# A change to a kernel

A Trainium2 kernel in raw Bass. Each change is traced through the code before it is run; then its result is given, and at the end why.

## The inputs

From the reference program:

~~~python
D_MODEL = 1024
BATCH = 1
SEQ = 512
DEPTH = 1
N_META = 16
EPS = 1e-6
DA_HEADS = 4
DA_HEAD_DIM = 64
DA_V_DIM = 2 * DA_HEAD_DIM
DA_WIDTH = DA_HEADS * DA_V_DIM
ROPE_THETA = 500000.0
ROPE_DIM = DA_HEAD_DIM // 4
Q_BLOCK = 128
GLA_HEADS = 4
GLA_DK = 64
GLA_DV = 128
GLA_WIDTH = GLA_HEADS * GLA_DV
GLA_GATE_RANK = 16
GLA_TAU = 16.0
GLA_CHUNK = 64
MIX_WIDTH = DA_WIDTH + GLA_WIDTH
IN_SIZES = (DA_HEADS * 2 * DA_HEAD_DIM, DA_HEADS * 2 * DA_HEAD_DIM, DA_WIDTH, GLA_HEADS * GLA_DK, GLA_HEADS * GLA_DK, GLA_WIDTH, GLA_WIDTH, GLA_GATE_RANK, GLA_GATE_RANK)
IN_WIDTH = sum(IN_SIZES)
PEER_HEADS = 8
PEER_NKEYS = 128
PEER_EXPERTS = PEER_NKEYS * PEER_NKEYS
PEER_KEY_DIM = 128
PEER_TOPK = 16
PEER_BLOCK = 256
POOL_WINDOWS = (2, 4, 8, 16)
POOL_GROUPS = len(POOL_WINDOWS)
POOL_WIDTH = D_MODEL
POOL_GROUP = POOL_WIDTH // POOL_GROUPS
SGU_CHUNK = 128
SGU_WIDTH = D_MODEL
SGU_HEADS = 8
SGU_HEAD_DIM = SGU_WIDTH // SGU_HEADS
N_BRANCHES = 2
D_FF = 2816
CONV_WIDTH = 3
def setup_inputs(seed=0):
    out = dict(first_inputs(seed))
    for name, value in second_inputs(seed + 1).items():
        if name != "x":
            out[name + "_2"] = value
    return out
def setup_inputs(seed=0):
    import zlib
    import numpy as np
    out = dict(_drawn_inputs(seed))
    spreads = {}
    factors = {'da_subln_w': 9.078,
     'gla_gate_b_f': 2.71,
     'gla_gate_b_b': 2.886,
     'gla_norm_w': 12.014,
     'final_norm_w': 7.257,
     'pool_scale_2': 8.485,
     'sgu_norm_2': 30.489,
     'b_spatial_2': 10.177,
     'conv_b_2': 4.41,
     'ple_norm_2': 200.0,
     'ln2_w': 12.604,
     'ffn_norm_2': 3.987}
    for name, (base, spread) in spreads.items():
        noise = np.random.default_rng([zlib.crc32(name.encode()), seed]).standard_normal(out[name].shape)
        drawn = base * np.exp(spread * noise) if base else spread * noise
        out[name] = jnp.asarray(drawn.astype(out[name].dtype))
    for name, factor in factors.items():
        out[name] = (out[name] * factor).astype(out[name].dtype)
    return out
~~~

## The kernel

This version passes the check below. Parts that the changes do not touch are left out, as marked.

~~~python
from contextlib import ExitStack
import concourse.bass as bass
import numpy as np
from concourse import mybir
P = 128
D = 1024
KC = D // P
T = 512
TT = T // P
M = 16
TM = T + M
HEADS = 4
DH = 64
ROPE = 8
LEVELS = (1, 2, 4, 8, 16, 32, 64, 128, 256)
NLEV = len(LEVELS)
SMALL = [s for s in LEVELS if s < P]
PH = 8
# ... lines 19 to 25 left out
WS = 64.0
GS = 16.0
ISW = 1.0 / WS
SLOTS = 4
N_Q, N_K, N_V, N_GV, N_GQ, N_GK, N_GR = 0, 4, 8, 12, 16, 18, 20
N_WO = 24
N_PQ = 32
# ... lines 33 to 90 left out
def build(nc, io, out):
# ... lines 92 to 94 left out
    with ctx:
        def sem(name):
            return ctx.enter_context(nc.semaphore(name))
        WORDS = 53200
        arena = ctx.enter_context(nc.sbuf_tensor("arena", [P, WORDS], f32))
        psum = ctx.enter_context(nc.psum_tensor("psum", [P, 8 * 512], f32))
# ... lines 101 to 111 left out
        def bank(b, n=512, off=0):
            return psum[:, b * 512 + off:b * 512 + off + n]
# ... lines 114 to 119 left out
        strip8 = base.take(P + 120)
# ... lines 121 to 127 left out
        small = base.take(64)
        ring = base.at
        wraw = v3(base.take(SLOTS * D), SLOTS)
# ... lines 131 to 134 left out
        xh = v3(base.take(KC * TM, f16), KC)
        xl = v3(base.take(KC * TM, f16), KC)
# ... lines 137 to 150 left out
        rtmp = v3(r.take(2 * T), 2)
        gv = v3(r.take(5 * T), 5)
        gq = v3(r.take(HEADS * T), HEADS)
        gk = v3(r.take(HEADS * TM), HEADS)
        sgr = v3(r.take(HEADS * T), HEADS)
        z32 = Region(r.at).take(TM)
        gT = v3(arena[:, r.at:r.at + 5 * T], 5)
# ... lines 158 to 162 left out
        gstd = v3(r.take(2 * P), 2)
        assert r.at <= FREE + HEADS * (T + TM)
        r = Region(ring)
        kt8, qt8 = (r.take((NLEV - 1) * T) for _ in range(2))
# ... lines 167 to 175 left out
        gTh, gTl = (v3(r.take(5 * T, f16), 5) for _ in range(2))
# ... lines 177 to 179 left out
        A = [v3(a[:, 0:TT * T], TT) for a in A_at]
# ... lines 181 to 275 left out
        slab_in = [sem(f"slab_in{i}") for i in range(SLOTS)]
        high_cut, low_cut, slab_done = sem("high_cut"), sem("low_cut"), sem("slab_done")
# ... lines 278 to 280 left out
        wz_cut = sem("wz_cut")
        dve_step, act_step, pool_step = sem("dve_step"), sem("act_step"), sem("pool_step")
        def slot(n):
            return n % SLOTS
# ... lines 285 to 307 left out
        class Norm:
# ... lines 309 to 324 left out
            def act(self, act, meanwhile=lambda: None):
                act.wait_ge(ss_done, self.i + 1)
                nc.scalar.activation(self.std, bank(self.b, TM if self.meta else P), ACT.Sqrt, bias=EPSC,
                                     scale=1.0 / D).then_inc(std_done, 1)
# ... lines 329 to 367 left out
            def dve(self, dve, dst=None, done=None):
# ... lines 369 to 376 left out
                for c in range(KC + 1):
# ... lines 378 to 383 left out
                    if c and self.cut:
                        dve.wait_ge(xh_done, self.nth * KC + c)
                        nc.vector.tensor_tensor(xl[:, c - 1, 0:self.cols], self.sq[:, c - 1, 0:self.cols],
                                                xh[:, c - 1, 0:self.cols], ALU.subtract).then_inc(xl_done, 1)
            def wait_cut(self, pe, c=KC - 1):
                pe.wait_ge(xl_done, self.nth * KC + c + 1)
# ... lines 390 to 396 stand in the diff
        zs = small[:, 12:16]
        rzs = small[:, 16:24]
        vss = small[:, 24:32]
        vrs = small[:, 32:40]
        PSC = small[:, 56:64]
# ... lines 402 to 405 left out
        def cut_high(act, g, s):
            act.wait_ge(slab_in[s], g * 16 + 16)
            wait(act, slab_done, g * SLOTS + (s + 1 - SLOTS))
            nc.scalar.activation(wh[:, s, :], wraw[:, s, :], ACT.Copy, scale=WS).then_inc(high_cut, 1)
        def cut_high_scaled(act, g, s):
            act.wait_ge(slab_in[s], g * 16 + 16)
            wait(act, slab_done, g * SLOTS + (s + 1 - SLOTS))
            nc.scalar.activation(wh[:, s, :], wraw[:, s, :], ACT.Copy, scale=WS).then_inc(slab_read, 1)
            act.wait_ge(slab_read, g * SLOTS + (s + 1 - LOW_POOL))
            nc.scalar.activation(wraw[:, s, :], wraw[:, s, :], ACT.Copy, scale=WS).then_inc(high_cut, 1)
        def cut_low(dve, g, s):
            dve.wait_ge(high_cut, g * SLOTS + (s + 1))
            nc.vector.scalar_tensor_tensor(out=wl[:, s, :], in0=wraw[:, s, :], scalar=WS, in1=wh[:, s, :],
                                           op0=ALU.mult, op1=ALU.subtract).then_inc(low_cut, 1)
        def cut_low_scaled(pool, g, s):
            pool.wait_ge(high_cut, g * SLOTS + (s + 1))
            nc.gpsimd.tensor_tensor(wl[:, s, :], wraw[:, s, :], wh[:, s, :], ALU.subtract).then_inc(low_cut, 1)
# ... lines 423 to 425 left out
            def upto(self, n):
                while self.n <= min(n, N_END - 1):
                    self.cut(self.eng, self.n // SLOTS, slot(self.n))
                    self.n += 1
# ... lines 430 to 432 left out
        def parts(ps, a_h, a_l, b_h, b_l, first, last):
            nc.tensor.matmul(ps, a_h, b_h, start=first, stop=False)
            nc.tensor.matmul(ps, a_h, b_l, start=False, stop=False)
            return nc.tensor.matmul(ps, a_l, b_h, start=False, stop=last)
        def chunk_pair(pe, n, banks, norm):
            for i in range(2):
                pe.wait_ge(low_cut, n + i + 1)
            for c in range(KC):
                norm.wait_cut(pe, c)
                for i in range(2):
                    last = parts(banks[i], *wslab(slot(n + i), c), xh[:, c, 0:T], xl[:, c, 0:T], c == 0, c == KC - 1)
                    if c == KC - 1:
# ... lines 445 to 452 stand in the diff
            sh = xh if sh is None else sh
            slo = xl if slo is None else slo
            pe.wait_ge(low_cut, n + 1)
            for c in range(kc) if half is None else range(half * kc // 2, (half + 1) * kc // 2):
                if norm is not None:
                    norm.wait_cut(pe, c)
                a = wslab(sl, c)
                last = parts(ps, *a, sh[:, c, 0:cols], slo[:, c, 0:cols], c == 0, c == kc - 1)
                if meta is not None:
                    last = parts(meta, *a, sh[:, c, T:TM], slo[:, c, T:TM], c == 0, c == kc - 1)
            if half != 0:
                last.then_inc(slab_done, 1)
        proj_out = sem("proj_out")
        rope_in, rope_mul, rope_out = sem("rope_in"), sem("rope_mul"), sem("rope_out")
        values_out = sem("values_out")
        z_done, z_out, gate_mm, gate_act, gate_out = (
            sem("z_done"), sem("z_out"), sem("gate_mm"), sem("gate_act"), sem("gate_out"))
        gate_cut = sem("gate_cut")
        sig_out, silu_out = sem("sig_out"), sem("silu_out")
# ... lines 472 to 475 left out
        osq_out, oss_done, ostd_out, oinv_out, oinv_spread, mixl_out = (
            sem("osq_out"), sem("oss_done"), sem("ostd_out"), sem("oinv_out"), sem("oinv_spread"),
            sem("mixl_out"))
        e_in, e_exp, kt_out, qt_out, lev_done, lev_out, lev_copied = (
            sem("e_in"), sem("e_exp"), sem("kt_out"), sem("qt_out"), sem("lev_done"),
            sem("lev_out"), sem("lev_copied"))
        em_in, em_exp, ktm_out, wide_done, wide_out, gav_done, gav_out = (
            sem("em_in"), sem("em_exp"), sem("ktm_out"), sem("wide_done"), sem("wide_out"), sem("gav_done"),
            sem("gav_out"))
        res_out = sem("res_out")
        NL = len(LEVELS)
        NS = len(SMALL)
        META = NL
        LEVEL_ORDER = (NS - 1, *range(NS - 1), NS, NS + 1)
# ... lines 490 to 495 stand in the diff
        def step(h, li):
            return h * NSTEP + STEPS.index(li)
        keys_in, pq_out, s_done, s_out, head_done, gsub_out, gexp_out = (
# ... lines 499 to 531 left out
        def expo(n, rows=P):
# ... lines 533 to 535 left out
        def need_level_free(eng, h, li):
            if li <= NS:
                eng.wait_ge(lev_done, (h - 1) * len(UNITS) + UNITS.index(li) + 1)
            else:
                eng.wait_ge(wide_done, h)
        def decayed(eng, do, h, li, src, dst, side, done):
            s = LEVELS[li]
            e = E[nth(h, li) % len(E)]
            eng.wait_ge(e_exp, step(h, li) + 1)
            if h >= 1:
                need_level_free(eng, h, li)
            for half in range(2):
                rows = slice(DH * half, DH * (half + 1))
                sd = side ^ half
                do.tensor_tensor(blocks(dst[li][rows, :], s, sd), blocks(src[rows, h, 0:T], s, sd),
                                 blocks(e[rows, :], s, sd), ALU.mult).then_inc(done, 1)
        block = ctx.enter_context(nc.Block())
        @block.sync
        def _(sp):
            sp.dma_start(X[:, :, T:TM], io["metaT"]).then_inc(meta_in, 16)
            for i in range(XL):
                c = slice(i * KC // XL, (i + 1) * KC // XL)
                sp.dma_start(X[:, c, 0:T], io["xT"][:, c, :]).then_inc(x_in[i], 16)
                if i == 0:
                    sp.dma_start(ones, io["ones"]).then_inc(ones_in, 16)
            sp.dma_start(vec, io["vec"]).then_inc(vecs_in, 16)
            for s in range(SLOTS):
                sp.dma_start(wraw[:, s, :], io["w"][s]).then_inc(slab_in[s], 16)
            for dst, name in ((ident, "ident"), (iota, "iota"), (perm, "perm"), (masks, "masks"), (ropec, "ropec"),
                              (ropes, "ropes"), (icnt, "icnt"), (io16, "io16"), (w2[0:DH], "w2"), (wz, "wz"), (strip, "strip"),
                              (steps, "steps"), (strip8, "strip8")):
                sp.dma_start(dst, io[name]).then_inc(consts_in, 16)
            def slabs(lo, hi):
                with sp.Fori(lo // SLOTS, hi // SLOTS) as g:
                    for s in range(SLOTS):
                        sp.wait_ge(low_cut, g * SLOTS + (s + 1 - SLOTS))
# ... lines 572 to 579 stand in the diff
            sp.wait_ge(g_done, GT * OCT * 2)
            for s in range(SLOTS):
                n = N_U + TAIL_AT // SLOTS * SLOTS + 2 * SLOTS + s
                sp.wait_ge(low_cut, n + 1 - SLOTS)
                sp.dma_start(wraw[:, s, :], io["w"][n]).then_inc(slab_in[s], 16)
            for s in range(GRP):
                sp.dma_start(vraw[:, s, :], io["v"][NK - GRP + s]).then_inc(vslab_in[s], 16)
            sp.wait_ge(g_stored[0], (GD + 1) // 2 * 16)
            sp.wait_ge(g_stored[1], GD // 2 * 16)
            def load_group(g, par, first=False):
                wait(sp, gated_out, (g - 1) * GRP)
# ... lines 591 to 595 left out
                for s in range(GRP):
                    sp.wait_ge(vlow_cut, g * GRP + (s + 1 - GRP))
                    sp.dma_start(vraw[:, s, :], io["v"][bass.ds(at + s, 1)].rearrange(
                        "a p n -> p (a n)")).then_inc(vslab_in[s], 16)
                    if not isinstance(g, int) or g > 1:
                        sp.wait_ge(gated_out, g * GRP + (s + 1 - GRP))
                    sp.wait_ge(act_stored[s], (g - 1) * 16 + 16)
# ... lines 603 to 625 left out
        def _(pe):
# ... lines 627 to 655 left out
            for part in range(2):
# ... lines 657 to 660 left out
                for g in range(4):
                    n = N_V + 4 * part + g
                    pe.wait_ge(low_cut, n + 1)
                    for c in range(2):
                        w_h, w_l = wslab(slot(n), c, 512)
                        for t in range(5):
                            cols = slice(t * P, (t + 1) * P) if t < TT else slice(T, TM)
                            b = value_bank(part, t)
                            if part == 1 and g + c == 0 and t >= 3:
                                pe.wait_ge(values_out, t - 2)
                            last = parts(psum[0:P if t < TT else M, b * 512:(b + 1) * 512],
# ... lines 672 to 695 stand in the diff
                        b = 4 + t if t < TT else 3
# ... lines 697 to 702 stand in the diff
                    u = 2 * turn + c
                    if u >= 2:
                        pe.wait_ge(exp_done, u - 1)
                    rows = slice(DH * c, DH * (c + 1))
                    a = q[rows, h, t * P:(t + 1) * P]
                    nc.tensor.matmul(bank(2 * c), a, k[rows, h, 0:T], start=True, stop=True)
                    nc.tensor.matmul(bank(2 * c + 1, M), a, k[rows, h, T:TM], start=True,
                                     stop=True).then_inc(score_done, 1)
# ... lines 711 to 716 stand in the diff
                    nc.tensor.transpose(bank(4 + par, P, j * P), pa[:, par, j * P:(j + 1) * P], ident)
                if turn >= 1:
                    pe.wait_ge(turn_out, turn)
                nc.tensor.transpose(psum[0:M, 6 * 512 + par * P:6 * 512 + (par + 1) * P],
                                    pa[:, par, T:TM], ident).then_inc(turn_done, 1)
            def mix_values(turn):
                h, t = divmod(turn, TT)
                pe.wait_ge(turn_out, turn + 1)
                if t == 0 and h >= 1:
                    pe.wait_ge(av_out, h)
                cols, qs = slice(h * P, (h + 1) * P), slice(t * P, (t + 1) * P)
                for j in range(TT):
# ... lines 729 to 742 stand in the diff
                h, li = divmod(n, NSTEP)[0], STEPS[n % NSTEP]
                if n >= 2:
                    pe.wait_ge(e_exp, n - 1)
                every = steps[:, NS + 2, :]
                for t in range(TT):
# ... lines 748 to 756 left out
                    rows = DH if li == META else P
# ... lines 758 to 764 left out
            pe.wait_ge(gate_cut, 1 + TT)
            for h in range(HEADS):
                cols = slice(h * P, h * P + DH)
                ps = bank(2, M, h * M)[0:DH]
                nc.tensor.matmul(ps, gTh[0:M, TT, cols], steps[0:M, NS, 0:M], start=True, stop=False)
                last = nc.tensor.matmul(ps, gTl[0:M, TT, cols], steps[0:M, NS, 0:M], start=False, stop=True)
            last.then_inc(em_in, 1)
            mix_values(HEADS * TT - 1)
            pe.wait_ge(turn_out, HEADS * TT)
# ... lines 774 to 788 stand in the diff
                    for t in range(TT):
                        g = h * TT + t
                        last = nc.tensor.matmul(bank(h, P, t * P), ident[:, 8 * g:8 * g + 1].to_broadcast([P, P]),
                                                gstd[:, k, :], start=True, stop=True)
                    last.then_inc(oinv_spread, 1)
            def head_values(h, j):
                if j == 0:
# ... lines 796 to 798 left out
                    if h >= 1:
                        pe.wait_ge(gav_out, h)
# ... lines 801 to 806 left out
            for h in range(HEADS):
                for i, li in enumerate(UNITS):
                    u = h * len(UNITS) + i
                    b = 4 + u % 2
                    if u >= 2:
                        ph, pi = divmod(u - 2, len(UNITS))
                        if UNITS[pi] in MASKED:
                            pe.wait_ge(lev_out, ph * len(MASKED) + MASKED.index(UNITS[pi]) + 1)
                        else:
                            pe.wait_ge(lev_copied, 3 * ph + (1 if UNITS[pi] == NS - 1 else 3))
# ... lines 817 to 829 left out
                    last.then_inc(lev_done, 1)
# ... lines 831 to 849 left out
                                     QT[NL - 1][:, off:off + 256], start=True, stop=True)
                pe.wait_ge(ktm_out, h + 2)
                nc.tensor.matmul(psum[0:M, 2 * 512:3 * 512], KTm[0:DH, h, :], QTm[0:DH, :], start=True,
# ... lines 853 to 868 stand in the diff
            for n in range(N_WO, N_PQ):
                i = n - N_WO
                if i >= 4:
                    pe.wait_ge(res_out, i - 3)
                chunk(pe, n, slot(n), bank(4 + n % 4), norm=Mixed() if i == 0 else None, half=1 if i < 4 else None)
# ... lines 874 to 985 left out
            for n in range(N_WP, N_SV):
                g = n - N_WP
                pe.wait_ge(low_cut, n + 1)
# ... lines 989 to 995 left out
                last.then_inc(slab_done, 1)
            for half in range(2):
                if half == 1:
                    pe.wait_ge(y_cut, KC)
                for g in range(4):
                    n = N_SV + 4 * half + g
                    pe.wait_ge(low_cut, n + 1)
                    for c in range(2):
                        w_h, w_l = wslab(slot(n), c, 512)
                        for t in range(TT):
                            cols = slice(t * P, (t + 1) * P)
                            last = parts(bank(4 * (1 - half) + t), xh[:, 2 * g + c, cols], xl[:, 2 * g + c, cols],
                                         w_h, w_l, g == 0 and c == 0, g == 3 and c == 1)
# ... lines 1009 to 1015 stand in the diff
                    last = nc.tensor.matmul(bank(6 + h % 2, P, t * P),
                                            V2[:, 2 * t + h // 4, h % 4 * P:(h % 4 + 1) * P],
# ... lines 1018 to 1110 left out
        def _(act):
            chain = Chain(act, act_step)
            cuts = Cuts(act, cut_high)
            act.wait_ge(pool_step, 1)
# ... lines 1115 to 1124 left out
            for n in range(N_Q, N_V):
                cuts.upto(n + 3)
                act.wait_ge(slab_done, n + 1)
                if n < N_K:
                    nc.scalar.activation(q[:, n, :], bank(n % 4), ACT.Copy, scale=ISW / 8).then_inc(rope_in, 1)
                else:
                    nc.scalar.activation(k[:, n - N_K, T:TM], bank(4 + n % 2, M), ACT.Copy, scale=ISW)
                    nc.scalar.activation(k[:, n - N_K, 0:T], bank(n % 4), ACT.Copy, scale=ISW).then_inc(rope_in, 1)
            act.wait_ge(consts_in, 208)
            nc.scalar.activation(wzh.rearrange("p a b -> p (a b)"), wz, ACT.Copy, scale=WS).then_inc(wz_cut, 1)
            for part in range(2):
                cuts.upto(N_V + 4 * part + 7)
                act.wait_ge(slab_done, N_V + 4 * part + 4)
                dst = (dv, gv)[part]
                for t in range(5):
                    rows = P if t < TT else M
# ... lines 1141 to 1147 stand in the diff
                    rows = slice(DH * c, DH * (c + 1))
# ... lines 1149 to 1181 stand in the diff
            for t in tiles_in:
# ... lines 1183 to 1191 stand in the diff
                if turn >= TT:
                    act.wait_ge(av_done, turn - TT + 1)
                nc.scalar.activation(aT[:, 0:TT, t * P:(t + 1) * P], v3(bank(4 + par), TT), ACT.Copy)
                nc.scalar.activation(aT[0:M, TT, t * P:(t + 1) * P],
                                     psum[0:M, 6 * 512 + par * P:6 * 512 + (par + 1) * P],
                                     ACT.Copy).then_inc(turn_out, 1)
            def head_out(h):
                act.wait_ge(av_done, TT * (h + 1))
                nc.scalar.activation(otmp[:, h, :], bank(7), ACT.Copy).then_inc(av_out, 1)
            for turn in range(HEADS * TT):
                for c in range(2):
                    u = 2 * turn + c
                    act.wait_ge(max_done, u + 1)
                    if turn >= 2:
                        act.wait_ge(diff_done, turn - 1)
# ... lines 1207 to 1223 stand in the diff
                                 scale=1.0 / (16 * GS)).then_inc(em_exp, 1)
            head_out(HEADS - 1)
            def step_exp(n):
                h, li = divmod(n, NSTEP)[0], STEPS[n % NSTEP]
                act.wait_ge(e_in, n + 1)
                if li == META:
                    if h >= 1:
                        act.wait_ge(wide_done, h)
                    dst = Em[0:DH, :]
# ... lines 1233 to 1235 left out
                        act.wait_ge(kt_out, 2 * (u - len(E) + 1))
                        act.wait_ge(qt_out, 2 * (u - len(E) + 1))
                    dst = E[u % len(E)]
# ... lines 1239 to 1250 stand in the diff
                act.wait_ge(gav_done, h + 1)
                if h == 0:
                    act.wait_ge(mixl_out, 1)
                nc.scalar.activation(otmp[:, h, :], bank(3), ACT.Copy).then_inc(gav_out, 1)
            def near_copy(h):
                u = h * len(UNITS)
                act.wait_ge(lev_done, u + 1)
                if h >= 2:
                    act.wait_ge(gav_done, h - 1)
                nc.scalar.activation(Adiag[h % 2], v3(bank(4 + u % 2), TT), ACT.Copy).then_inc(lev_copied, 1)
            def pair_copy(h):
                u = (h + 1) * len(UNITS) - 1
                act.wait_ge(lev_done, u + 1)
                src = v3(bank(4 + u % 2), TT)
                for odd in range(2):
                    nc.scalar.activation(pairs(h % 2, odd), src[:, odd::2, :], ACT.Copy).then_inc(lev_copied, 1)
            def wide_copy(h):
                act.wait_ge(wide_done, h + 1)
                for half in range(2):
                    off = T // 2 if half == 0 else 0
                    nc.scalar.activation(A[h % 2][:, 2 * half:2 * half + 2, off:off + 256], v3(bank(half), 2),
                                         ACT.Copy).then_inc(wide_out, 1)
                nc.scalar.activation(Am[h % 2][0:M, :], psum[0:M, 2 * 512:3 * 512], ACT.Copy).then_inc(wide_out, 1)
            for n in range(1, HEADS * NSTEP + 3):
                h, p = divmod(n, NSTEP)
                if n < HEADS * NSTEP:
# ... lines 1277 to 1282 stand in the diff
                    near_copy(h)
                if n == 2:
                    head_squares(0, aT)
                if n == 4:
# ... lines 1287 to 1296 stand in the diff
                cuts.upto(n + 3)
                act.wait_ge(res_out, n - N_WO + 1)
                n2.square(n - N_WO)
            n2.act(act)
            def query_out(m, n, side):
                act.wait_ge(slab_done, n + 1)
                wait(act, s_done, m - 1)
                nc.scalar.activation(pq[:, side, :], bank(side), ACT.Copy, scale=ISW).then_inc(pq_out, 1)
            def scores_out(m, head, hp, side):
                act.wait_ge(s_done, m + 1)
                wait(act, head_done, head - 1)
                nc.scalar.activation(s_[hp][:, side, :], bank(2 + side), ACT.Copy).then_inc(s_out, 1)
# ... lines 1309 to 1315 left out
            def early_gelu(e, n, x, b, k, buf=act_p, before=act_p):
                if 0 < e <= SPILLED:
                    store_early(e - 1, (x - 1) % 4, before)
                act.wait_ge(slab_done, n + 1)
                if e < NK:
                    wait(act, act_stored[x], k * 16)
                nc.scalar.activation(buf[:, x, :], bank(b, ND), ACT.Gelu, scale=ISW).then_inc(gelu_out, 1)
# ... lines 1323 to 1413 left out
            for n in range(N_POOL, N_WP):
# ... lines 1415 to 1418 left out
                nc.scalar.activation(zp[c % 2][:, 16:16 + T], bank(n % 4), ACT.Copy,
                                     scale=ISW).then_inc(zpool_out, 1)
# ... lines 1421 to 1430 left out
            for half in range(2):
                cuts.upto(N_SV + 4 * half + 7)
                act.wait_ge(slab_done, N_SV + 4 * half + 4)
                for t in range(TT):
                    nc.scalar.activation(V2[:, 2 * t + half, :], bank(4 * (1 - half) + t), ACT.Gelu,
                                         scale=ISW).then_inc(v_out, 1)
# ... lines 1437 to 1441 left out
            nc.scalar.activation(vrs[:, 0:TT], vss[:, 0:TT], ACT.Sqrt, bias=EPSC,
                                 scale=1.0 / D).then_inc(vstd_out, 1)
# ... lines 1444 to 1448 left out
            for n in range(N_GA, N_WO2):
# ... lines 1450 to 1452 left out
                if i % 2 == 0:
                    act.wait_ge(slab_done, n + 1)
                    wait(act, branch_out, b - 1)
                    nc.scalar.activation(gat[:, b % 2, :], bank(n % 4), ACT.Sigmoid,
                                         scale=ISW).then_inc(gsig_out, 1)
# ... lines 1458 to 1464 left out
            def up_turn(i):
                for pair in range(2):
                    for side in range(2):
# ... lines 1468 to 1471 left out
                        nc.scalar.activation(upb[s][:, 2:2 + T], bank(s), ACT.Copy,
                                             scale=ISW).then_inc(up_out, 1)
# ... lines 1474 to 1506 left out
            for n in range(N_PG, N_END):
# ... lines 1508 to 1513 left out
                nc.scalar.activation(pgs[:, c, :], bank(2 + c % 4), ACT.Sigmoid,
                                     scale=ISW).then_inc(psig_out, 1)
# ... lines 1516 to 1520 left out
        def _(dve):
# ... lines 1522 to 1538 left out
            def rope(n):
# ... lines 1540 to 1554 left out
                if m is not None:
                    a = nc.vector.tensor_tensor(m, m, rtmp[:, 1, 0:M], ALU.add)
                dchain.link(a)
            for n in range(N_Q, N_V):
                cuts.upto(n + 3)
                if n >= 1:
                    rope(n - 1)
            rope(N_V - 1)
            dve.wait_ge(wz_cut, 1)
# ... lines 1564 to 1581 stand in the diff
                decayed(dve, nc.vector, h, li, gq, QT, 1, qt_out)
            def scores_max(turn):
                for c in range(2):
                    u = 2 * turn + c
                    dve.wait_ge(score_done, u + 1)
                    nc.vector.tensor_reduce(nmx[:, u % 4:u % 4 + 1], psum[:, 2 * c * 512:2 * c * 512 + TM],
                                            AX.X, ALU.max, negate=True).then_inc(max_done, 1)
            def difference(turn):
# ... lines 1590 to 1596 left out
                if turn >= 2:
                    dve.wait_ge(turn_done, turn - 1)
                nc.vector.scalar_tensor_tensor(out=pa[:, par, :], in0=pr[:, 2 * par, :],
# ... lines 1600 to 1608 stand in the diff
                nc.vector.reciprocal(gstd[:, k, :], gstd[:, k, :]).then_inc(oinv_out, 1)
            def head_norm(k, w, h):
                dve.wait_ge(oinv_spread, k * HEADS + h + 1)
# ... lines 1612 to 1614 left out
                if k:
                    dchain.link(nc.vector.tensor_tensor(o, o, sgr[:, h, :], ALU.mult))
# ... lines 1617 to 1620 left out
            def level_out(h, li):
                u = h * len(UNITS) + UNITS.index(li)
                dve.wait_ge(lev_done, u + 1)
# ... lines 1624 to 1629 left out
            nc.vector.tensor_tensor(KTm[0:DH], gk[0:DH, :, T:TM], v3(Emm, HEADS)[0:DH], ALU.mult).then_inc(ktm_out, 1)
            dve.wait_ge(pool_step, 3)
            for h in range(HEADS):
                for p, li in enumerate(STEPS):
                    if li == META:
                        dve.wait_ge(e_exp, step(h, li) + 1)
# ... lines 1636 to 1959 left out
            nc.vector.tensor_tensor(ptl, prw, pth, ALU.subtract).then_inc(p_cut, 1)
            cuts.upto(N_PP + 2)
            dve.wait_ge(slab_done, N_PP)
# ... lines 1963 to 1975 left out
                                        ALU.add).then_inc(ple_out, 1)
            Norm("final2", 0).dve(dve, dst=yout, done=y_out)
        @block.gpsimd
# ... lines 1979 to 1998 stand in the diff
            Norm("ln2", 3).add_squares(pool)
            pool.wait_ge(low_cut, LOW_POOL)
            def own_fetch(k):
# ... lines 2002 to 2006 left out
                if k == PICKS + ROWS_G:
                    pool.wait_ge(slab_done, N_POOL)
# ... lines 2009 to 2058 left out
def tables():
# ... lines 2060 to 2078 left out
        before = (i[:, None] > i[None]) & (i[:, None] <= first[None])
# ... lines 2080 to 2083 left out
    return {
# ... lines 2085 to 2088 left out
        "strip8": np.tile(((np.arange(P + 120) // 8) == 15).astype(np.float32), (P, 1)), "steps": steps, "io16": np.tile(np.arange(16, dtype=np.float32), (P, 1)),
    }
def layout(a):
# ... lines 2092 to 2095 left out
    def rows(w):
# ... lines 2097 to 2108 left out
    heads = lambda x: x.reshape(PH, -1, P, D)
    queries = np.concatenate([heads(chunks(f["peer_w_q"][0])), heads(u[:WOVEN])], 1).reshape(-1, P, D)
    parts = [chunks(dq), chunks(dk), rows(dvw), rows(gvw), chunks(gqw), chunks(gkw), chunks(grw),
# ... lines 2112 to 2127 left out
    for at, half, side, z in ((0, 0, "f", zf), (32, 1, "b", zb)):
# ... lines 2129 to 2141 left out
def kernel(**inputs):
# ... lines 2143 to 2146 left out
    io = {n: nc.dram_tensor(f"in_{n}", v.shape, mybir.dt.from_np(v.dtype), kind="ExternalInput").ap()
# ... lines 2148 to 2153 left out
~~~

## The check

Each version is built for the chip and then run in the instruction-level simulator with its race detector on. The run must end, and the outputs must be finite and agree with the reference within bounds. A version can fail by a data race, a semaphore race, a deadlock, NaN or inf, wrong values, a read of memory that it has not written, or a refusal by the build. The simulator fills memory that was never written with NaN and refuses most reads of bytes that still belong to an earlier tile.

## Change 1, to the kernel above

~~~diff
--- before.py
+++ after.py
@@ -390,7 +390,6 @@
         EPSC = small[:, 0:1]
         NLAM = small[:, 1:2]
         SUBW = small[:, 2:3]
-        GSC = small[:, 40:41]
         LAMP = small[:, 4:6]
         LAME = small[:, 6:8]
         nmx = small[:, 8:12]
@@ -445,8 +444,6 @@
                         last.then_inc(slab_done, 1)
         def value_bank(part, t):
             return (5 * part + t) % 8
-        G_BANKS = {N_GQ: 2, N_GQ + 1: 3, N_GK: 4, N_GK + 1: 0}
-        G_META = {N_GK: 1, N_GK + 1: 5}
         def wslab(sl, c, n=P):
             return wh[:, sl, c * n:(c + 1) * n], wl[:, sl, c * n:(c + 1) * n]
         def chunk(pe, n, sl, ps, sh=None, slo=None, kc=KC, meta=None, norm=None, half=None, cols=T):
@@ -490,6 +487,7 @@
         STEPS = (*LEVEL_ORDER[:5], META, *LEVEL_ORDER[5:])
         NSTEP = len(STEPS)
         UNITS = (NS - 1, -1, *range(NS - 1), NS)
+        SUM_BANKS = (0, 6)
         MASKED = [li for li in UNITS if li not in (NS - 1, NS)]
         def nth(h, li):
             return h * NL + LEVEL_ORDER.index(li)
@@ -572,8 +570,10 @@
                         sp.dma_start(wraw[:, s, :], io["w"][bass.ds(g * SLOTS + s, 1)].rearrange(
                             "a p n -> p (a n)")).then_inc(slab_in[s], 16)
             slabs(SLOTS, N_WO)
-            sp.wait_ge(wide_done, HEADS)
-            slabs(N_WO, N_PQ + SLOTS)
+            for s in range(SLOTS):
+                sp.wait_ge(lev_done, (HEADS - 1) * len(UNITS) + 1 + max(UNITS.index(2 * s), UNITS.index(2 * s + 1)))
+                sp.dma_start(wraw[:, s, :], io["w"][N_WO + s]).then_inc(slab_in[s], 16)
+            slabs(N_WO + SLOTS, N_PQ + SLOTS)
             sp.wait_ge(res_out, KC)
             sp.dma_start(keysT, io["keysT"]).then_inc(keys_in, 16)
             slabs(N_PQ + SLOTS, N_U + TAIL_AT // SLOTS * SLOTS + 2 * SLOTS)
@@ -672,24 +672,21 @@
                                          xh[:, 2 * g + c, cols], xl[:, 2 * g + c, cols], w_h, w_l,
                                          g == 0 and c == 0, g == 3 and c == 1)
                     last.then_inc(slab_done, 1)
+            pe.wait_ge(wz_cut, 2)
             pe.wait_ge(values_out, 5)
-            for n in range(N_GQ, N_GR):
-                if n == N_GK:
-                    pe.wait_ge(values_out, 10)
-                chunk(pe, n, slot(n), bank(G_BANKS[n]), meta=bank(G_META[n], M) if n >= N_GK else None)
-            pe.wait_ge(wz_cut, 2)
             for c in range(KC):
                 a = wzh[:, c, :], wzl[:, c, :]
-                parts(psum[0:DH, 6 * 512:7 * 512], *a, xh[:, c, 0:T], xl[:, c, 0:T], c == 0, c == KC - 1)
-                last = parts(psum[0:DH, 7 * 512:7 * 512 + M], *a, xh[:, c, T:TM], xl[:, c, T:TM], c == 0,
+                parts(psum[0:DH, 2 * 512:3 * 512], *a, xh[:, c, 0:T], xl[:, c, 0:T], c == 0, c == KC - 1)
+                last = parts(psum[0:DH, 3 * 512:3 * 512 + M], *a, xh[:, c, T:TM], xl[:, c, T:TM], c == 0,
                              c == KC - 1)
             last.then_inc(z_done, 1)
-            pe.wait_ge(proj_out, 4)
-            for n in range(N_GR, N_WO):
-                if n == N_WO - 1:
-                    pe.wait_ge(gate_out, 1)
-                chunk(pe, n, slot(n), bank(n % 4))
-                if n == N_GR:
+            pe.wait_ge(values_out, 10)
+            for n in range(N_GQ, N_GR):
+                i = n - N_GQ
+                if i >= 2:
+                    pe.wait_ge(proj_out, i - 1)
+                chunk(pe, n, slot(n), bank((0, 1, 2, 1)[i]), meta=bank(0, M, (i - 2) * M) if n >= N_GK else None)
+                if i == 0:
                     pe.wait_ge(z_out, 3)
                     for t in (TT, *range(TT)):
                         rows, cols = (P, slice(t * P, (t + 1) * P)) if t < TT else (M, slice(T, TM))
@@ -697,6 +694,9 @@
                         nc.tensor.matmul(psum[0:rows, b * 512:(b + 1) * 512], z32[0:DH, cols],
                                          w2[0:DH].rearrange("p h d -> p (h d)"), start=True,
                                          stop=True).then_inc(gate_mm, 1)
+            for n in range(N_GR, N_WO):
+                pe.wait_ge(gate_out, 1 + (n - N_GR + 1))
+                chunk(pe, n, slot(n), bank(4 + n - N_GR))
             def scores(turn):
                 h, t = divmod(turn, TT)
                 for c in range(2):
@@ -711,6 +711,8 @@
             def turn_over(turn):
                 par = turn % 2
                 pe.wait_ge(diff_done, turn + 1)
+                if turn == 0:
+                    pe.wait_ge(silu_out, HEADS)
                 if turn >= 2:
                     pe.wait_ge(turn_out, turn - 1)
                 for j in range(TT):
@@ -729,14 +731,15 @@
                     nc.tensor.matmul(bank(7, P, t * P), dv[:, j, cols], aT[:, j, qs], start=j == 0, stop=False)
                 nc.tensor.matmul(bank(7, P, t * P), dv[0:M, TT, cols], aT[0:M, TT, qs], start=False,
                                  stop=True).then_inc(av_done, 1)
-            pe.wait_ge(silu_out, HEADS)
-            pe.wait_ge(gate_out, 1 + TT)
+            pe.wait_ge(proj_out, 4)
             for turn in range(HEADS * TT):
                 scores(turn)
-                if turn >= 1:
-                    turn_over(turn - 1)
+                if turn >= 3:
+                    mix_values(turn - 3)
                 if turn >= 2:
-                    mix_values(turn - 2)
+                    turn_over(turn - 2)
+            mix_values(HEADS * TT - 3)
+            turn_over(HEADS * TT - 2)
             turn_over(HEADS * TT - 1)
             mix_values(HEADS * TT - 2)
             def exponents(n):
@@ -774,15 +777,16 @@
             exponents(0)
             pe.wait_ge(av_out, HEADS)
             exponents(1)
-            def head_sums(k, sqs):
-                for h in range(HEADS):
+            def head_sums(k, sqs, heads=range(HEADS)):
+                for h in heads:
                     pe.wait_ge(osq_out, k * HEADS + h + 1)
                     for t in range(TT):
                         g = h * TT + t
-                        last = nc.tensor.matmul(bank(0, P), strip8[:, 120 - 8 * g:120 - 8 * g + P],
+                        last = nc.tensor.matmul(bank(SUM_BANKS[k], P), strip8[:, 120 - 8 * g:120 - 8 * g + P],
                                                 sqs[:, h, t * P:(t + 1) * P], start=g == 0,
                                                 stop=g == HEADS * TT - 1)
-                last.then_inc(oss_done, 1)
+                if h == HEADS - 1:
+                    last.then_inc(oss_done, 1)
             def head_spread(k):
                 pe.wait_ge(oinv_out, k + 1)
                 for h in range(HEADS):
@@ -853,16 +857,18 @@
                                  stop=True).then_inc(wide_done, 1)
                 if step(h, NS + 1) + 2 < HEADS * NSTEP:
                     exponents(step(h, NS + 1) + 2)
+            pe.wait_ge(e_exp, HEADS * NSTEP)
+            head_sums(1, A[0], range(HEADS - 1))
             for j in range(TT + 1):
                 head_values(HEADS - 1, j)
-            pe.wait_ge(gav_out, HEADS)
-            head_sums(1, A[0])
             class Mixed:
                 def wait_cut(self, pe, c):
                     pe.wait_ge(mixl_out, max(1, c - HEADS + 2))
             n2 = Norm("ln2", 3)
             pe.wait_ge(mixl_out, 1)
             for i in range(4):
+                if i == 1:
+                    head_sums(1, A[0], (HEADS - 1,))
                 if i == 2:
                     head_spread(1)
                 chunk(pe, N_WO + i, slot(N_WO + i), bank(4 + i), half=0)
@@ -1009,7 +1015,7 @@
                     last.then_inc(slab_done, 1)
             def mix_tokens(h):
                 if h == 0:
-                    pe.wait_ge(pool_step, 3 + (1 + TT) + 1)
+                    pe.wait_ge(pool_step, 3 + 1)
                     pe.wait_ge(v_normed, TT)
                 wait(pe, mix_read, h - 1)
                 for t in range(TT):
@@ -1141,7 +1147,14 @@
                     b = value_bank(part, t)
                     nc.scalar.activation(dst[0:rows, t, :], psum[0:rows, b * 512:(b + 1) * 512], ACT.Copy,
                                          scale=ISW).then_inc(values_out, 1)
-            for n in range(N_GQ, N_GR):
+            act.wait_ge(z_done, 1)
+            act.wait_ge(pool_step, 2)
+            nc.scalar.activation(z32[0:M, 0:T], psum[0:M, 2 * 512:3 * 512], ACT.Copy, scale=ISW).then_inc(z_out, 1)
+            nc.scalar.activation(z32[32:32 + M, 1:T], psum[32:32 + M, 2 * 512:3 * 512 - 1], ACT.Copy,
+                                 scale=ISW).then_inc(z_out, 1)
+            nc.scalar.activation(z32[0:M, T:TM], psum[0:M, 3 * 512:3 * 512 + M], ACT.Copy,
+                                 scale=ISW).then_inc(z_out, 1)
+            def gated_out_of(n):
                 cuts.upto(n + 3)
                 act.wait_ge(slab_done, n + 1)
                 for c in range(2):
@@ -1149,33 +1162,21 @@
                     for half in range(2):
                         d = slice(DH * half, DH * (half + 1))
                         if n < N_GK:
-                            last = nc.scalar.activation(gq[d, 2 * (n - N_GQ) + c, :],
-                                                        bank(G_BANKS[n])[rows], ACT.Copy,
+                            last = nc.scalar.activation(gq[d, 2 * (n - N_GQ) + c, :], bank(n - N_GQ)[rows], ACT.Copy,
                                                         scale=ISW / 8)
                         else:
-                            h = 2 * (n - N_GK) + c
-                            nc.scalar.activation(gk[d, h, T:TM],
-                                                 bank(G_META[n], M)[rows],
-                                                 ACT.Copy, scale=ISW)
-                            last = nc.scalar.activation(gk[d, h, 0:T],
-                                                        bank(G_BANKS[n])[rows], ACT.Copy,
-                                                        scale=ISW)
-                last.then_inc(proj_out, 1)
-            act.wait_ge(z_done, 1)
-            act.wait_ge(pool_step, 2)
-            nc.scalar.activation(z32[0:M, 0:T], psum[0:M, 6 * 512:7 * 512], ACT.Copy, scale=ISW).then_inc(z_out, 1)
-            nc.scalar.activation(z32[32:32 + M, 1:T], psum[32:32 + M, 6 * 512:7 * 512 - 1], ACT.Copy,
-                                 scale=ISW).then_inc(z_out, 1)
-            nc.scalar.activation(z32[0:M, T:TM], psum[0:M, 7 * 512:7 * 512 + M], ACT.Copy,
-                                 scale=ISW).then_inc(z_out, 1)
-            cuts.upto(N_WO - 1)
+                            last = nc.scalar.activation(gk[d, 2 * (n - N_GK) + c, 0:T], bank(2 - (n - N_GK))[rows],
+                                                        ACT.Copy, scale=ISW)
+                return last
             def gate_tile(t):
                 return (P, bank(4 + t)) if t < TT else (M, psum[0:M, 3 * 512:4 * 512])
             tiles_in = (TT, *range(TT))
+            gated_out_of(N_GQ).then_inc(proj_out, 1)
             for i, t in enumerate(tiles_in):
                 rows, x = gate_tile(t)
                 act.wait_ge(gate_mm, i + 1)
                 chain.link(nc.scalar.activation(gtmp[0:rows, t, :], x, ACT.Abs))
+            gated_out_of(N_GQ + 1).then_inc(proj_out, 1)
             for t in tiles_in:
                 rows, _ = gate_tile(t)
                 chain.link(nc.scalar.activation(gtmp[0:rows, t, :], gtmp[0:rows, t, :], ACT.Exp, scale=-1.0))
@@ -1183,9 +1184,22 @@
                 rows, _ = gate_tile(t)
                 nc.scalar.activation(gtmp[0:rows, t, :], gtmp[0:rows, t, :], ACT.Ln,
                                      bias=one[0:rows]).then_inc(gate_act, 1)
+            gated_out_of(N_GK).then_inc(proj_out, 1)
+            for i, t in enumerate(tiles_in):
+                rows, _ = gate_tile(t)
+                act.wait_ge(gate_out, i + 1)
+                nc.scalar.activation(gTh[0:rows, t, :], gT[0:rows, t, :], ACT.Copy, scale=GS).then_inc(gate_act, 1)
+            gated_out_of(N_GK + 1)
+            for h in range(HEADS):
+                for half in range(2):
+                    last = nc.scalar.activation(gk[DH * half:DH * (half + 1), h, T:TM],
+                                                bank(0, M, h // 2 * M)[DH * (h % 2):DH * (h % 2 + 1)], ACT.Copy,
+                                                scale=ISW)
+            last.then_inc(proj_out, 1)
+            cuts.upto(N_WO - 1)
             for n in range(N_GR, N_WO):
                 act.wait_ge(slab_done, n + 1)
-                nc.scalar.activation(sgr[:, n - N_GR, :], bank(n % 4), ACT.Sigmoid, scale=ISW).then_inc(sig_out, 1)
+                nc.scalar.activation(sgr[:, n - N_GR, :], bank(4 + n - N_GR), ACT.Sigmoid, scale=ISW).then_inc(sig_out, 1)
             def turn_copy(turn):
                 par, t = turn % 2, turn % TT
                 act.wait_ge(turn_done, turn + 1)
@@ -1207,17 +1221,13 @@
                     nc.scalar.activation(pr[:, u % 4, :], psum[:, 2 * c * 512:2 * c * 512 + TM], ACT.Exp,
                                          bias=nmx[:, u % 4:u % 4 + 1],
                                          accum_out=zs[:, u % 4:u % 4 + 1]).then_inc(exp_done, 1)
-                if turn >= 1:
-                    turn_copy(turn - 1)
-                    if turn > TT and turn % TT == 1:
-                        if turn == TT + 1:
+                if turn >= 2:
+                    turn_copy(turn - 2)
+                    if turn > TT and turn % TT == 2:
+                        if turn == TT + 2:
                             act.wait_ge(gate_cut, 1 + TT)
                         head_out(turn // TT - 1)
-                if turn <= TT:
-                    t = tiles_in[turn]
-                    rows = P if t < TT else M
-                    act.wait_ge(gate_out, turn + 1)
-                    nc.scalar.activation(gTh[0:rows, t, :], gT[0:rows, t, :], ACT.Copy, scale=GS).then_inc(gate_act, 1)
+            turn_copy(HEADS * TT - 2)
             turn_copy(HEADS * TT - 1)
             act.wait_ge(em_in, 1)
             nc.scalar.activation(Emm[0:DH, :], bank(2, HEADS * M)[0:DH], ACT.Exp,
@@ -1239,12 +1249,12 @@
                 nc.scalar.activation(dst, expo(n, DH if li == META else P), ACT.Exp,
                                      scale=1.0 / (16 * GS)).then_inc(e_exp, 1)
             step_exp(0)
-            def head_squares(k, sqs):
-                for h in range(HEADS):
+            def head_squares(k, sqs, heads=range(HEADS)):
+                for h in heads:
                     nc.scalar.activation(sqs[:, h, :], otmp[:, h, :], ACT.Square).then_inc(osq_out, 1)
             def head_roots(k):
                 act.wait_ge(oss_done, k + 1)
-                nc.scalar.activation(gstd[:, k, :], bank(0, P), ACT.Sqrt, bias=EPSC,
+                nc.scalar.activation(gstd[:, k, :], bank(SUM_BANKS[k], P), ACT.Sqrt, bias=EPSC,
                                      scale=1.0 / P).then_inc(ostd_out, 1)
             act.wait_ge(av_out, HEADS)
             def values_out_(h):
@@ -1277,6 +1287,8 @@
                     step_exp(n)
                 if p == 0:
                     pair_copy(h - 1)
+                    if h == HEADS:
+                        cuts.upto(N_WO + 1)
                 if p == 1 and h >= 1:
                     wide_copy(h - 1)
                 if p == 2 and h < HEADS:
@@ -1287,10 +1299,13 @@
                     head_roots(0)
                 if p == 8 and 1 <= h < HEADS:
                     values_out_(h - 1)
+                    if h == HEADS - 1:
+                        act.wait_ge(gav_out, HEADS - 1)
+                        head_squares(1, A[0], range(HEADS - 1))
             cuts.upto(N_WO + 3)
             values_out_(HEADS - 1)
             act.wait_ge(gav_out, HEADS)
-            head_squares(1, A[0])
+            head_squares(1, A[0], (HEADS - 1,))
             head_roots(1)
             n2 = Norm("ln2", 3)
             for n in range(N_WO, N_PQ):
@@ -1564,18 +1579,22 @@
             nc.vector.scalar_tensor_tensor(out=wzl.rearrange("p a b -> p (a b)"), in0=wz, scalar=WS,
                                            in1=wzh.rearrange("p a b -> p (a b)"), op0=ALU.mult,
                                            op1=ALU.subtract).then_inc(wz_cut, 1)
-            cuts.upto(N_V + 11)
-            for n in range(N_GQ, N_GR):
-                cuts.upto(n + 3)
-            cuts.upto(N_WO - 1)
+            cuts.upto(N_GQ + 4)
             for i, t in enumerate((TT, *range(TT))):
                 rows, x = (P, bank(4 + t)) if t < TT else (M, psum[0:M, 3 * 512:4 * 512])
                 dve.wait_ge(gate_act, i + 1)
                 nc.vector.scalar_tensor_tensor(out=gT[0:rows, t, :], in0=x, scalar=0.0, in1=gtmp[0:rows, t, :],
                                                op0=ALU.min, op1=ALU.subtract).then_inc(gate_out, 1)
+            cuts.upto(N_GK + 3)
+            for i, t in enumerate((TT, *range(TT))):
+                rows = P if t < TT else M
+                dve.wait_ge(gate_act, 1 + TT + i + 1)
+                nc.vector.scalar_tensor_tensor(out=gTl[0:rows, t, :], in0=gT[0:rows, t, :], scalar=GS,
+                                               in1=gTh[0:rows, t, :], op0=ALU.mult, op1=ALU.subtract).then_inc(gate_cut, 1)
+            cuts.upto(N_WO - 1)
             for n in range(N_GR, N_WO):
                 dve.wait_ge(sig_out, n - N_GR + 1)
-                nc.vector.scalar_tensor_tensor(out=sgr[:, n - N_GR, :], in0=bank(n % 4), scalar=ISW,
+                nc.vector.scalar_tensor_tensor(out=sgr[:, n - N_GR, :], in0=bank(4 + n - N_GR), scalar=ISW,
                                                in1=sgr[:, n - N_GR, :], op0=ALU.mult,
                                                op1=ALU.mult).then_inc(silu_out, 1)
             def queries(h, li):
@@ -1600,9 +1619,9 @@
                                                scalar=rz_[:, 0:1], in1=pr[:, 2 * par + 1, :],
                                                op0=ALU.mult, op1=ALU.add).then_inc(diff_done, 1)
             for turn in range(HEADS * TT):
+                scores_max(turn)
                 if turn >= 1:
                     difference(turn - 1)
-                scores_max(turn)
             difference(HEADS * TT - 1)
             def head_inverse(k):
                 dve.wait_ge(ostd_out, k + 1)
@@ -1979,20 +1998,17 @@
         def _(pool):
             nc.gpsimd.memset(EPSC, EPS).then_inc(pool_step, 1)
             nc.gpsimd.memset(z32[0:DH], 1.0).then_inc(pool_step, 1)
-            pool.wait_ge(slab_done, N_WO)
-            nc.gpsimd.memset(GSC, GS)
+            pool.wait_ge(wz_cut, 2)
+            nc.gpsimd.memset(rtmp, 0.0)
+            pool.wait_ge(low_cut, N_WO)
             nc.gpsimd.memset(kt8, 0.0)
-            nc.gpsimd.memset(qt8, 0.0)
-            nc.gpsimd.memset(rtmp, 0.0).then_inc(pool_step, 1)
+            for n in range(N_GR, N_WO):
+                pool.wait_ge(slab_done, n + 1)
+                for part in range(2):
+                    at = part * SLOTS * D // 2 + slot(n) * D // 2
+                    last = nc.gpsimd.memset(qt8[:, at:at + D // 2], 0.0)
+            last.then_inc(pool_step, 1)
             pool.wait_ge(pool_step, 3)
-            for i, t in enumerate((TT, *range(TT))):
-                rows = P if t < TT else M
-                pool.wait_ge(gate_act, 1 + TT + i + 1)
-                nc.gpsimd.tensor_tensor(gT[0:rows, t, :], gT[0:rows, t, :], GSC[0:rows].to_broadcast([rows, T]),
-                                        ALU.mult).then_inc(pool_step, 1)
-                pool.wait_ge(pool_step, 4 + i)
-                nc.gpsimd.tensor_tensor(gTl[0:rows, t, :], gT[0:rows, t, :], gTh[0:rows, t, :],
-                                        ALU.subtract).then_inc(gate_cut, 1)
             for h in range(HEADS):
                 for li in LEVEL_ORDER:
                     decayed(pool, nc.gpsimd, h, li, gk, KT, 0, kt_out)
~~~

### Trace

1. The hunks in order.
   - GSC, G_BANKS and G_META are dropped. SUM_BANKS = (0, 6) is new.
   - SP loads slabs 24..27 per slot on `lev_done`, then runs slabs(28, 36).
   - PE moves z to banks 2/3, the gq/gk chunks to banks 0,1,2,1 with both metas in bank 0, and the gr chunks to banks 4..7.
   - The PE attention pipeline is one turn deeper, with the `silu_out` wait inside turn_over(0).
   - head_sums is split by heads; k=1 uses bank 6.
   - The `pool_step` wait in mix_tokens drops from 3+5+1 to 4.
   - ACT reorders z, gates, gq/gk and the gTh copies. turn_copy lags by two, squares of heads 0..2 are early, and slabs 24 and 25 are cut early.
   - DVE computes gTl and runs scores_max before difference.
   - Pool splits its memsets and loses the gate loop.

2. z banks. value_bank gives part 0 banks 0..4 and part 1 banks 5,6,7,0,1. Is bank 2 or 3 still being read? `pe.wait_ge(values_out, 5)` covers all of part 0, and part 1 never touches them. `wz_cut` 2 covers wzh/wzl. Closed.

3. gq/gk on PE.
   - n=16 uses bank 0 and n=17 bank 1, both after `values_out` 10.
   - n=18 uses bank 2 (z read, `z_out` 3) and meta columns 0..15 of bank 0, after `proj_out` 1.
   - n=19 uses bank 1 after `proj_out` 2, and bank 0 columns 16..31.
   - Its meta start clears the bits of bank 0. The Trainium skill's PSUM page says a first matmul clears bits and not data over the bank, and the n=18 group has finished accumulating, so its sums survive.
   - ACT reads `bank(2 - (n - N_GK))`, so 2 then 1. Metas are read after slab 19 is done, through `h // 2 * M` and rows `h % 2`, matching h = 2(n-18)+c. Correct.

4. Gate banks. The tail uses bank 3 (z meta read, `z_out` 3) and tiles use 4..7 (values copied). For n=20..23 PE waits `gate_out` 2..5, so bank 4+t has been read by DVE, whose `gate_act` wait follows every Abs. z32 shares gT's address; could gT's write precede the z32 read? Ln follows all five Abs, each after its `gate_mm`. Closed.

5. Can the cuts deadlock? DVE upto(20) needs ACT's high cut 20, made in gated_out_of(17) after `slab_done` 17, which PE gives without proj waits. ACT then waits slab 17, whose `low_cut` 18 comes earlier in the same DVE run. Exp and Ln give `gate_act` 1..5, and DVE gives `gate_out` 1..5. DVE upto(21) needs high cut 21, from gated_out_of(18) after slab 18. PE n=18 needs `low_cut` 19 and `proj_out` 1, both available. ACT's gTh copies wait only for `gate_out`. DVE gTl waits `gate_act` 6..10. ACT cuts 22 in gated_out_of(19) and 23 afterwards, needing slabs 19 and 20 done. PE n=20 needs `low_cut` 21, made before the gTl loop. No cycle.

6. gTh/gTl are now written while PE still reads xh/xl. Could they share bytes? The intervening region lines are left out. Printed uses limit it: the half-0 output chunks read xh and xl chunks 0..3 after `mixl_out` 1, and ACT waits `mixl_out` 1 at values_out_(0), while exponents still need gTh/gTl. The pair cannot cover those chunks; 2560 contiguous words cannot fit in the 1056-word gap of xh chunks 4..7. An overlap with the end of xl remains unsettled by printed lines, and nothing printed shows one.

7. Pool. kt8 is 4096 words, the same as wraw; `low_cut` 24 means every low cut has read wraw, and SP reloads only after `lev_done`. qt8 pieces are 512 words at part*2048 + slot*512. With wh and wl following wraw, each piece is one slot of one of them, freed by `slab_done` n+1. The GPSIMD queue is FIFO per core and completion needs all cores, so the last memset's increment also covers kt8 and rtmp. The rtmp memset waits `wz_cut` 2, which DVE issues after its last rope; DVE is FIFO. Pool's five gate increments are gone, so 3+5+1 becomes 4.

8. Attention. scores(0) uses banks 0..3: `proj_out` 4 covers 0..2, and bank 3 was read before `gate_out` 2. Rope results are covered by the DVE waits already passed. turn_over(0) waits `silu_out` 4 before touching banks 4 and 6, and bank 7 is later still.
   - Turn 2: PE scores(2), turn_over(0); ACT exp(2), turn_copy(0).
   - Turn 6: PE mix(3), turn_over(4). ACT turn_copy(4) needs `turn_done` 5 and `av_done` 1; head_out(0) needs `av_done` 4, from mix(3), already issued. PE mix(4) at turn 7 gets `av_out` 1.
   - Turn 15: mix(12) needs `av_out` 3, given at ACT turn 14. The tail is mix(13), over(14), over(15), mix(14), then mix(15): each once. turn_over(15) needs `turn_out` 15, given by the first trailing turn_copy.

9. Does DVE's swapped order overwrite nmx, zs or pr? scores_max(t) follows `score_done`, behind `exp_done` 2t-1, so exp of turn t-2 has read its nmx. exp(t) waits `diff_done` t-1, so difference(t-2) has read pr and zs. difference(t) waits `turn_done` t-1, so the pa half is free. No cycle: difference(t-1) needs turn_over(t-3), issued at PE turn t-1.

10. SP's early loads. Slot s covers kt8 levels 2s and 2s+1. UNITS is (6,-1,0,1,2,3,4,5,7), so the waits are 31, 33, 35, 36. need_level_free confirms KT level li≤7 is free at that count. But wl slot 0 covers QT level 4, whose unit comes after count 31: does the cut race? ACT's early cut follows pair_copy(3), which waits `lev_done` 36, and DVE follows `high_cut`. Closed. The omitted `low_cut` wait is implied by Pool's wait and `lev_done`.

11. Early squares. At n=38, values_out_(2) waits `gav_done` 3, so PE has finished A[0] for head 2; head 3 uses A[1]. ACT waits `gav_out` 3 before reading otmp. PE waits `e_exp` 40 and then `osq_out` 5..7, all reachable.

12. Bank 6 holds an open accumulation through head_values (bank 3) and chunk 24 (bank 4), neither of which touches it. The expo banks are unprinted, but every expo read is complete at `e_exp` 40. Heads 0..2 start at g=0, head 3 stops at g=15, and only then `oss_done` fires. Chunk 26 takes bank 6 after head_spread(1) waits `oinv_out` 2, which follows ACT's sqrt read. Bank 3 is read before ACT issues the last square, so the removed `gav_out` wait is covered by `osq_out` 8.

13. One order risk: chunk 24's `low_cut` 25 now precedes the final sums. If DVE cut slab 24 only after head_inverse(1), a hang would follow. Those DVE lines are left out; ACT's matching order cuts slabs 24..27 before the last squares.

14. gTl arithmetic: gT*GS - gTh matches the former two-step value. gT is ordered through `gate_out` to `gate_act`, and all operands are SBUF. `gate_cut` still totals 5.

15. No printed line gives a failure. The riskiest new access is the early cut into wh/wl over QT, closed by pair_copy's `act.wait_ge(lev_done, u + 1)`. What remains rests on unseen lines (steps 6 and 13). The forecast is a pass.

Verdict before the run: it passes the check (chance of passing: 77 in 100).

### Result

The version passed the check. It also gave the right result on a Trainium2 chip.

## Why change 1 passed

A near version failed with a data race:

~~~text
RaceCondition: Single-core race (core 0)
WRITE(arena) without proper synchronization with prior op WRITE(arena) which is Pool instruction #8, but this WRITE is only synchronized with Pool instructions through #6.
Prior Instruction I-17432 :  PL Memset wait:S[low_cut]>=24 out=[dt.float32@arena_set+3926:[[53200, 128], [1, 4096]]] mode=Const constant=0 
Current Instruction I-17446 :  PL TensorTensor wait:S[e_exp]>=1 out=[dt.float32@arena_set+6998:[[53200, 64], [128, 4], [1, 64]]] in=[dt.float32@arena_set+38646:[[53200, 64], [128, 4], [1, 64]], dt.float32@arena_set+13174:[[53200, 64], [128, 4], [1, 64]]] op=AluOpType.mult  update:S[kt_out]++1
~~~

From that version to this one:

~~~diff
--- before.py
+++ after.py
@@ -2009,4 +2009,5 @@
                     last = nc.gpsimd.memset(qt8[:, at:at + D // 2], 0.0)
             last.then_inc(pool_step, 1)
+            pool.wait_ge(pool_step, 3)
             for h in range(HEADS):
                 for li in LEVEL_ORDER:
~~~

The easiest place to break is on Pool itself. Change 1 keeps `nc.gpsimd.memset(kt8, 0.0)` without an increment, and Pool's own `decayed(pool, nc.gpsimd, h, li, gk, KT, 0, kt_out)` then writes into kt8. What keeps it right is `pool.wait_ge(pool_step, 3)`, which stands after the memsets as an unchanged line of the diff. Counts 1 and 2 come from EPSC and z32; `last.then_inc(pool_step, 1)` gives 3. Each core takes its shares in order and completion needs all eight, so that increment also covers the earlier kt8 memset.

The near version differs by this one wait. Its message names the kt8 memset at 3926 (4096 words) and I-17446 at 6998. The difference, 3072 = 6 × 512, is level 6, first in LEVEL_ORDER. I-17446 waits only for `e_exp` >= 1, and the checker finds it synchronized through Pool #6, not the memset, #8.

The rule comes from the message, and from the Trainium skill's GPSIMD page: consecutive Pool instructions are no barrier between cores. I-17446 is the half at partitions 0..63, where the cores match the memset's. The half starting at partition 64 uses other cores than the memset did there, so the hazard is real; the near version's effect on a chip is not run.

The trace in hindsight. The forecast was right. Step 7 comes closest: it says the last memset's increment "also covers kt8 and rtmp", which is true, but it never names Pool's own later write of kt8 nor the `pool.wait_ge(pool_step, 3)` that consumes the increment. Step 15 ranked the early cut over QT instead.

Step 5 is false in "needing slabs 19 and 20 done": cuts 22 and 23 wait `slab_done` 19 and 20, so slabs 18 and 19. Likewise "after slab 18" for cut 21: it needs `slab_done` 18, slab 17.

Steps 6 and 13 rested on left-out lines, as did the placing of wh and wl in step 7. The pass settles step 13's hang doubt and shows no race from step 6's overlap.

To carry over. When a Pool clear is rearranged, check that Pool's own later writes to those bytes still wait on an increment carried by the clear itself or by a later Pool compute instruction (here the last memset), or come after an explicit drain, above all where a later operand starts at another partition.
